# A change to a kernel

A Trainium2 kernel in raw Bass. Each change is traced through the code before it is run; then its result is given, and at the end why.

## The inputs

From the reference program:

~~~python
D_MODEL = 1024
BATCH = 1
SEQ = 2048
DEPTH = 1
DEC_BATCH = 8
DEC_SEQ = 16
PAST_LEN = 1024
CHUNK = 64
HEAD_DIM = 64
N_HEADS_A = 8
N_HEADS_B = 8
WIDTH_A = N_HEADS_A * HEAD_DIM
WIDTH_B = N_HEADS_B * HEAD_DIM
MIX_WIDTH = WIDTH_A + WIDTH_B
Q_BLOCK = 128
LEFT_CHUNKS = 8
LEFT_REACH = LEFT_CHUNKS * CHUNK
BAND = LEFT_REACH + CHUNK
REL_CLIP = 128
D_FF = -(-(8 * D_MODEL) // (3 * 256)) * 256
D_IN = 3 * WIDTH_A + N_HEADS_A + 3 * WIDTH_B
EPS = 1e-6
SCALE = HEAD_DIM ** -0.5
kernel_name = "hymba_fox_chunkband_stream_encoder"
_drawn_inputs = setup_inputs
def setup_inputs(seed: int = 0) -> dict:
    key = jax.random.key(seed)
    ks = jax.random.split(key, 20)
    nrm = jax.random.normal
    f32 = jnp.float32
    b_len = min(LEFT_REACH, PAST_LEN)
    gain = lambda k, n: 1.0 + 0.05 * nrm(k, (DEPTH, n), f32)
    return {
        "x_prompt": nrm(ks[0], (BATCH, SEQ, D_MODEL), f32),
        "x_sample": nrm(ks[1], (DEC_BATCH, DEC_SEQ, D_MODEL), f32),
        "cache_a_k": nrm(ks[2], (DEPTH, DEC_BATCH, PAST_LEN, N_HEADS_A, HEAD_DIM), f32),
        "cache_a_v": nrm(ks[3], (DEPTH, DEC_BATCH, PAST_LEN, N_HEADS_A, HEAD_DIM), f32),
        "cache_a_logf": jax.nn.log_sigmoid(4.0 + nrm(ks[4], (DEPTH, DEC_BATCH, PAST_LEN, N_HEADS_A), f32)),
        "cache_b_k": nrm(ks[5], (DEPTH, DEC_BATCH, b_len, N_HEADS_B, HEAD_DIM), f32),
        "cache_b_v": nrm(ks[6], (DEPTH, DEC_BATCH, b_len, N_HEADS_B, HEAD_DIM), f32),
        "norm_mix_pre": gain(ks[7], D_MODEL),
        "w_in": nrm(ks[8], (DEPTH, D_MODEL, D_IN), f32) * D_MODEL ** -0.5,
        "b_forget": 4.0 + 0.5 * nrm(ks[9], (DEPTH, N_HEADS_A), f32),
        "rel_bias": 0.1 * nrm(ks[10], (DEPTH, N_HEADS_B, 2 * REL_CLIP + 1), f32),
        "gain_out_a": gain(ks[11], WIDTH_A),
        "gain_out_b": gain(ks[12], WIDTH_B),
        "w_out": nrm(ks[13], (DEPTH, MIX_WIDTH, D_MODEL), f32) * MIX_WIDTH ** -0.5,
        "norm_mix_post": gain(ks[14], D_MODEL),
        "norm_ffn_pre": gain(ks[15], D_MODEL),
        "w_gate": nrm(ks[16], (DEPTH, D_MODEL, D_FF), f32) * D_MODEL ** -0.5,
        "w_up": nrm(ks[17], (DEPTH, D_MODEL, D_FF), f32) * D_MODEL ** -0.5,
        "w_down": nrm(ks[18], (DEPTH, D_FF, D_MODEL), f32) * D_FF ** -0.5,
        "norm_ffn_post": gain(ks[19], D_MODEL),
    }
def setup_inputs(seed=0):
    import zlib
    import numpy as np
    out = dict(_drawn_inputs(seed))
    spreads = {}
    factors = {}
    for name, (base, spread) in spreads.items():
        noise = np.random.default_rng([zlib.crc32(name.encode()), seed]).standard_normal(out[name].shape)
        drawn = base * np.exp(spread * noise) if base else spread * noise
        out[name] = __import__('jax').numpy.asarray(drawn.astype(out[name].dtype))
    for name, factor in factors.items():
        out[name] = (out[name] * factor).astype(out[name].dtype)
    return out
~~~

## The kernel

This version passes the check below. Parts that the changes do not touch are left out, as marked.

~~~python
import concourse.bass as bass
from concourse import mybir
from collections import namedtuple
from contextlib import ExitStack
F32 = mybir.dt.float32
F32R = mybir.dt.float32r
ALU = mybir.AluOpType
ACT = mybir.ActivationFunctionType
AX = mybir.AxisListType
ds = bass.ds
P = 128
D = 1024
KD = D // P
SEQ = 2048
NB, NQ = 8, 16
PAST_A, PAST_B = 1024, 512
TOK = SEQ + NB * NQ
NT = TOK // P
H, HD = 8, 64
GW = H * HD
FF = 2816
NJ = FF // P
# ... lines 23 to 27 left out
def f32(ap):
    return ap.bitcast(F32)
class Mem:
    def __init__(self, nc, ctx, tag, keep):
        self.nc, self.ctx, self.tag, self.keep, self.sems = nc, ctx, tag, keep, []
    def sb(self, name, shape, dt=F32):
        return self.ctx.enter_context(self.nc.sbuf_tensor(f"{self.tag}_{name}", shape, dt))
    def ps(self, name, shape):
        return self.ctx.enter_context(self.nc.psum_tensor(f"{self.tag}_{name}", shape, F32))
    def sem(self, name):
        s = self.keep.enter_context(self.nc.semaphore(f"{self.tag}_{name}"))
        self.sems.append(s)
        return s
# ... lines 41 to 58 left out
def front(nc, t, keep, neg_c):
# ... lines 60 to 81 left out
    with ExitStack() as ctx:
# ... lines 83 to 134 left out
        with nc.Block() as block:
            @block.sync
            def _(sp):
                def load_x(c):
                    if c >= NT:
                        return
                    if c >= NX:
                        sp.wait_ge(s_xl, c - NX + 1)
                        sp.wait_ge(s_sq, c - NX + 1)
                    sp.dma_start(xr[c % NX], t["xT"][:, :, c * P:(c + 1) * P]).then_inc(s_xr[c % NX], 16)
# ... lines 145 to 310 left out
            def _(act):
# ... lines 312 to 332 left out
                def evict(q, c):
# ... lines 334 to 338 left out
                    nc.scalar.activation(vo[n % 2][:], pv[n % 2][:, 0:CW], ACT.Copy, scale=rcol[:, c:c + 1]).then_inc(s_ve, 1)
                    if q == 0:
                        nc.scalar.activation(fcol[:, c, :], pv[n % 2][:, CW:WX], ACT.Copy, scale=rcol[:, c:c + 1]).then_inc(s_fe, 1)
                def lf_out(r):
# ... lines 343 to 348 left out
                    nc.scalar.activation(lfc[:, :w], pz[r][0:H, :w], ACT.Copy).then_inc(s_lc, 1)
                    if r < NR - 1:
                        if r >= 1:
                            act.wait_ge(s_scan, r)
                        nc.scalar.activation(nlf[:, :w], pz[r][0:H, :w], ACT.Copy, scale=-1.0).then_inc(s_nl, 1)
# ... lines 354 to 380 left out
            def _(dve):
# ... lines 382 to 431 left out
                def caches():
# ... lines 433 to 437 left out
                    nc.vector.tensor_scalar(css, css, -1.0, None, ALU.mult).then_inc(s_css, 1)
                def z_out(q, i):
# ... lines 440 to 445 left out
                    nc.vector.tensor_tensor(zo[n % NZO][:, :w], pz[b][:, :w], rb[:, t0:t0 + w], ALU.mult).then_inc(s_ze, 1)
# ... lines 447 to 459 left out
                def diagonal(c):
# ... lines 461 to 465 left out
                    nc.vector.tensor_scalar(red[c % 2][:], eye[:], rcol[:, c:c + 1], None, ALU.mult).then_inc(s_dg, 1)
                dve.wait_ge(s_rel, 16)
                nc.vector.tensor_copy(ext[:, 0:P - 1], rel[:, 2 * CLIP:].to_broadcast([H, P - 1])).then_inc(s_ext, 1)
                nc.vector.tensor_copy(ext[:, P - 1:], rel[:, ::-1]).then_inc(s_ext, 1)
                near = PAST_B + NQ - 1 - CLIP
                nc.vector.tensor_copy(ext2[:, 0:near], rel[:, 2 * CLIP:].to_broadcast([H, near])).then_inc(s_ext, 1)
# ... lines 472 to 482 left out
                dve.wait_ge(s_skew, 16 * (P // 16))
                for q in range(NV, NS):
                    for i in range(2 * NBK):
                        z_out(q, i)
                        if i == 3:
                            low(q + 1)
QB = SEQ // P
NPAIR = 2 * H // 2
NST = 2 * NB
NKA, NKB = PAST_A // P, PAST_B // P
def all_jobs():
    out = [("fox", p, i) for p in range(NPAIR // 2) for i in range(QB)]
    band = [("band", p, i) for p in range(NPAIR // 2, NPAIR) for i in range(QB)]
    every = len(band) // NST
    for x, job in enumerate(band):
# ... lines 498 to 501 left out
JOBS = all_jobs()
NJOB = len(JOBS)
PAIR_AT = [JOBS.index(("fox" if p < NPAIR // 2 else "band", p, 0)) for p in range(NPAIR)]
# ... lines 505 to 509 left out
def job_tiles(n):
    kind, p, i = JOBS[n]
    if kind == "stream":
        return list(range(stream_keys(p) + 1))
    return list(range(max(0, i - 4) if kind == "band" else 0, i + 1))
# ... lines 515 to 541 left out
def value_order(order):
# ... lines 543 to 547 left out
            out[n, g] = held[:k]
            held = held[k:] + [(n, g)]
    out["rest"] = held
# ... lines 551 to 557 stand in the diff
    M0 = counted(min(len(job_groups(n)[-1]), 2) for n in range(NJOB) if JOBS[n][0] == "fox")
    ORDER = attend_order()
    VALUES = value_order(ORDER)
# ... lines 561 to 565 left out
    WIDE = PAIR_AT[NPAIR // 2]
# ... lines 567 to 576 left out
        return LONGS[n][0], LONGS[n][1 if len(LONGS[n]) > 1 else 0]
    with ExitStack() as ctx:
        m = Mem(nc, ctx, "att", keep)
# ... lines 580 to 588 stand in the diff
        sx = [m.sb(f"sx{u}", [P, 2, SEQ]) for u in range(NSX)]
        pts = [m.sb(f"pts{u}", [P, 2, 4, P]) for u in range(NPT)]
        ot = m.sb("ot", [P, P])
# ... lines 592 to 604 left out
        S = [[m.ps(f"s{e}{u}", [P, 512]) for u in range(2)] for e in range(2)]
# ... lines 606 to 609 left out
        bt = [sx[u][:, 1, 5 * P:5 * P + LMAX] for u in (1, 0)]
        qr = [sx[u][:, 0, LMAX:LMAX + GW].rearrange("p (c t) -> p c t", c=CH) for u in (1, 0)]
        kn = [sx[2][:, 0, LMAX:LMAX + GW].rearrange("p (c t) -> p c t", c=CH),
# ... lines 613 to 618 stand in the diff
        s_v = [m.sem(f"v{u}") for u in range(2)]
        s_b = [m.sem(f"bias{u}") for u in range(2)]
        s_b0 = m.sem("bias_first")
        s_v0 = m.sem("v_first")
        s_os = [m.sem(f"o_stored{u}") for u in range(NOS)]
        (s_pool, s_mk, s_hi, s_lo, s_sc, s_bi, s_ex, s_tr, s_ca, s_cd, s_pv, s_ot, s_to, s_rc, s_ev, s_es, s_st, s_rd, s_far, s_near, s_brel) = (
            m.sem(n) for n in (
                "pool_consts", "masked_bias", "split_high", "split_low", "scores", "biased", "exp", "turned", "copied_act",
                "copied_dve", "pv", "stream_o", "stream_turned", "recips", "evicted", "stream_evicted", "sums_turned", "recips_stored", "far_in", "near_in", "tables"))
# ... lines 628 to 634 left out
        def fox(p):
            return p < NPAIR // 2
        def rows(p):
            return (0, 128 * p) if fox(p) else (2 * GW, 128 * (p - NPAIR // 2))
        def splits_at(n):
            kind, p, i = JOBS[n]
            return [8 * (p + 1) + i - 4] if kind != "stream" and p + 1 < NPAIR and 4 <= i < 12 else []
# ... lines 642 to 665 left out
        with nc.Block() as block:
            @block.sync
            def _(sp):
                def load_raw(x):
                    p, c = x // 8, CHUNKS[x % 8]
                    base, off = rows(p)
# ... lines 672 to 677 left out
                def load_v(p):
                    u = p % 2
                    if p >= 2:
                        sp.wait_ge(s_pv, T0[PAIR_AT[p - 1]])
                    sp.dma_start(vv[u][:], t["v"][0:SEQ, p * P:(p + 1) * P].rearrange("(a p) c -> p a c", p=P)).then_inc(s_v[u], 16)
                def load_bias(p):
                    u = p % 2
                    if p >= 2:
                        sp.wait_ge(s_bi, 2 * S0[PAIR_AT[p - 1]])
                    for e in range(2):
                        sp.dma_start(bb[u][:, e, :], neg_c[2 * p + e:2 * p + e + 1, :].to_broadcast([P, SEQ])).then_inc(s_b[u], 16)
                def store(n):
                    kind, p, i = JOBS[n]
                    evicted(sp, n)
                    if kind == "stream":
                        band, b = divmod(p, NB)
# ... lines 694 to 697 left out
                def load_queries(band):
                    r0 = band * 2 * GW
                    sp.wait_ge(s_tr, T0[WIDE - 2 + 2 * band])
                    sp.dma_start(qr[band], t["zT"][r0:r0 + GW, SEQ:].rearrange("(c p) t -> p c t", p=P)).then_inc(l_q[band], 16)
                    sp.wait_ge(s_tr, T0[WIDE - 1 + band])
                    sp.dma_start(kn[band], t["zT"][r0 + GW:r0 + 2 * GW, SEQ:].rearrange("(c p) t -> p c t", p=P)).then_inc(l_q[band], 16)
                def load_keys(s):
                    band, b = divmod(s, NB)
                    keys = t["cache_bk"] if band else t["cache_ak"]
                    for h in range(stream_keys(s) // 4):
                        x = HALVES.index((s, h))
                        if x < 2:
                            sp.wait_ge(s_bi, 2 * S0[WIDE])
                        else:
                            ps, ph = HALVES[x - 2]
                            sp.wait_ge(s_sc, S0[STREAM_AT[ps]] + ph + 1)
                        sp.dma_start(kr[x % 2], keys[b][:, :, h * 512:(h + 1) * 512]).then_inc(l_k[x % 2], 16)
                def load_table(s):
                    band, b = divmod(s, NB)
                    if band == 0:
                        if s >= 2:
                            sp.wait_ge(s_bi, 2 * S0[STREAM_AT[s - 2] + 1])
                        else:
                            sp.wait_ge(s_tr, T0[WIDE - 2 + 2 * s])
                        sp.dma_start(bt[s % 2], t["csum"][b * H:(b + 1) * H, None, :].to_broadcast([H, NQ, LMAX])).then_inc(l_b[s % 2], 16)
                    elif b == 0:
                        sp.wait_ge(s_bi, 2 * S0[STREAM_AT[s - 2] + 1])
# ... lines 725 to 730 left out
                def load_values(s):
                    band, b = divmod(s, NB)
                    vals = t["cache_bv"] if band else t["cache_av"]
                    for h in range(stream_keys(s) // 4):
                        x = HALVES.index((s, h))
                        if x < 2:
                            sp.wait_ge(s_bi, 2 * S0[WIDE])
# ... lines 738 to 744 left out
                    sp.dma_start(vnew[0:NQ], t["v"][SEQ + b * NQ:SEQ + (b + 1) * NQ, band * GW:(band + 1) * GW]).then_inc(l_n, 16)
                def load_first(c0, c1, b_sem, v_sem):
                    for e in range(2):
                        sp.dma_start(bb[0][:, e, c0:c1], neg_c[e:e + 1, c0:c1].to_broadcast([P, c1 - c0])).then_inc(b_sem, 16)
# ... lines 749 to 758 left out
                sp.dma_start(far[:], bass.AP(rbd.tensor, rbd.offset + 2 * CLIP, [[0, P], [2 * CLIP + 1, H]]),
                             allow_slow_non_contiguous=True).then_inc(s_far, 16)
                for h in range(H):
                    walk = bass.AP(sk.tensor, sk.offset + h * P * 3 * P + P - 1, [[3 * P - 1, P], [1, 2 * P]])
                    sp.dma_start(brel[:, h, 3 * P:5 * P], walk).then_inc(s_near, 16)
                for n in range(NJOB):
                    kind, p, i = JOBS[n]
                    if kind != "stream" and p + 1 < NPAIR:
# ... lines 767 to 780 left out
                    if n - 1 in STREAM_AT and JOBS[n - 1][1] + 1 < NST:
                        load_values(JOBS[n - 1][1] + 1)
                        if JOBS[n - 1][1] + 2 < NST:
# ... lines 784 to 789 stand in the diff
                sp.wait_ge(s_rc, 1)
                sp.dma_start(recips.rearrange("(u p) q -> p u q", p=P), inverse).then_inc(s_rd, 16)
                for u in range(NOS):
# ... lines 793 to 795 left out
            def _(pool):
# ... lines 797 to 799 left out
                nc.gpsimd.affine_select(out=mask[:], in_=mask[:], compare_op=ALU.is_ge, fill=NEG, base=0,
                                        pattern=[[-1, P]], channel_multiplier=1).then_inc(s_pool, 1)
                nc.gpsimd.affine_select(out=eye[:], in_=eye[:], compare_op=ALU.not_equal, fill=1.0, base=0,
                                        pattern=[[-1, P]], channel_multiplier=1).then_inc(s_pool, 1)
                pool.wait_ge(s_pool, 4)
                def masked(n):
                    kind, p, i = JOBS[n]
# ... lines 807 to 817 left out
                    if 4 <= i < 12:
                        pool.wait_ge(s_bi, 2 * S0[n - 2])
                    if n == 12:
                        pool.wait_ge(s_dc, 1)
                    if i > 12:
                        pool.wait_ge(s_bi, 2 * S0[n])
                    nc.gpsimd.tensor_tensor(out[:, :, w - P:], bb[u][:, :, i * P:(i + 1) * P],
                                            mask[:, None, :].to_broadcast([P, 2, P]), ALU.add).then_inc(s_mk, 1)
# ... lines 826 to 843 left out
                def band_table():
                    pool.wait_ge(s_far, 16)
                    nc.gpsimd.tensor_copy(brel[:, :, 0:3 * P], far[:, :, None].to_broadcast([P, H, 3 * P])).then_inc(s_brel, 1)
# ... lines 847 to 852 left out
                def split(x):
# ... lines 854 to 859 left out
                    if p >= 2:
                        pool.wait_ge(s_sc, S0[PAIR_AT[p - 1]])
                    if c >= 4:
                        nc.gpsimd.tensor_scalar(part[:], part[:], SCALE, None, ALU.mult).then_inc(s_psc, 1)
# ... lines 864 to 885 left out
            def _(pe):
                def stream_score(n, g):
                    s = JOBS[n][1]
                    band, b = divmod(s, NB)
                    k = S0[n] + g
                    c0, w = pieces(s)[g]
                    if g == 0:
                        pe.wait_ge(s_qb, s + 1)
                        pe.wait_ge(l_q[band], 32)
# ... lines 895 to 903 left out
                    last.then_inc(s_sc, 1)
                def score(n, g):
                    kind, p, i = JOBS[n]
# ... lines 907 to 926 left out
                    last.then_inc(s_sc, 1)
# ... lines 928 to 976 left out
                def values(n, g):
                    kind, p, i = JOBS[n]
# ... lines 979 to 1030 left out
            def _(act):
# ... lines 1032 to 1040 left out
                def exps(n, e):
# ... lines 1042 to 1049 left out
                    kind, p, i = JOBS[n]
# ... lines 1051 to 1056 left out
                    nc.scalar.activation(sx[n % NSX][:, e, :w], sx[n % NSX][:, e, :w], ACT.Exp, bias=nm[n % NSX][:, e:e + 1],
                                         scale=-1.0, accum_out=total).then_inc(s_ex, 1)
# ... lines 1059 to 1084 left out
            def _(dve):
# ... lines 1086 to 1119 left out
                def block_queries(s):
                    band, b = divmod(s, NB)
                    if s % NB == 0:
                        dve.wait_ge(l_q[band], 32)
                    if s >= 2:
                        dve.wait_ge(s_sc, S0[STREAM_AT[s - 2] + 1])
# ... lines 1126 to 1130 left out
                def stream_biased(n, g):
# ... lines 1132 to 1134 left out
                    dve.wait_ge(s_sc, k + 1)
# ... lines 1136 to 1147 left out
                def biased(n, g):
                    kind, p, i = JOBS[n]
# ... lines 1150 to 1158 left out
                    dve.wait_ge(s_sc, k + 1)
# ... lines 1160 to 1194 left out
                def stream_outward(n):
# ... lines 1196 to 1201 left out
                    nc.vector.scalar_tensor_tensor(ot[:], po[n % 2][:, 0:P], rc[:], mine[:], ALU.mult, ALU.mult).then_inc(s_ot, 1)
# ... lines 1203 to 1210 left out
                def invert_sums():
                    dve.wait_ge(s_st, 1)
                    dve.wait_ge(s_plo, 8 * (NPAIR - 1))
# ... lines 1214 to 1242 left out
                invert_sums()
                for x in ended:
                    evict(x)
# ... lines 1246 to 1251 stand in the diff
        w = max(w for _, w in TWIN)
        first = ctx.enter_context(nc.sbuf_tensor("ahead_first", [P, KD * 2 * w], F32))
        second = ctx.enter_context(nc.sbuf_tensor("ahead_second", [P, 2 * KD * P], F32))
        self.hidden = first[:].rearrange("p (k t) -> p k t", k=KD)
        self.weights = second[:].rearrange("p (a k c) -> p a k c", a=2, k=KD)
        self.act = first[:, 0:NJ * P].rearrange("p (j t) -> p j t", j=NJ)
        self.down = [first[:, NJ * P + 512 * u:NJ * P + 512 * (u + 1)] for u in range(4)]
# ... lines 1259 to 1266 stand in the diff
    s_ahead = m.sem("ahead")
    s_gains = m.sem("gains_late")
    st1 = [m.sem(f"x1_stored{u}") for u in range(3)]
    sth = [m.sem(f"h_stored{u}") for u in range(2)]
    (s_g, s_wh, s_wl, s_c, s_on, s_sq, s_q1, s_q2, s_st, s_var, s_r, s_oh, s_ol, s_y, s_ta, s_yb, s_s1, s_v1, s_r1, s_y1, s_x1,
# ... lines 1272 to 1274 left out
    return (l_w, l_o, l_r, l_x, s_ahead, s_gains, st1, sth, s_g, s_wh, s_wl, s_c, s_on, s_sq, s_q1, s_q2, s_st, s_var, s_r, s_oh, s_ol,
            s_y, s_ta, s_yb, s_s1, s_v1, s_r1, s_y1, s_x1, s_s2, s_v2, s_r2, s_h, s_th, s_ht)
class Arena:
    def __init__(self, nc, ctx, tag, size):
        self.nc, self.tag = nc, tag
        self.base = -(-nc.sbuf_base // 32) * 32
        ctx.enter_context(nc.sbuf_tensor(f"{tag}_arena", [P, size // 4], F32))
    def at(self, name, shape, dt, offset):
        return self.nc.alloc_sbuf_tensor_at(f"{self.tag}_{name}", shape, dt, offset=self.base + offset)
XB = 4 * (KD // 2) * max(w for _, w in TWIN)
AT_WH, AT_WL, AT_SUMS = (0, 28672), (10240, 38912), 20480
AT_V, AT_RAW, AT_SR, AT_X = 49152, 57344, 65536, 83008
AT_P = AT_X + 14 * XB
# ... lines 1288 to 1294 stand in the diff
    def at(name, shape, dt, offset):
        return nc.alloc_sbuf_tensor_at(f"mix_{name}", shape, dt, offset=base + offset)
    def row(name, offset):
        return at(name, [P, D], F32, offset)
# ... lines 1299 to 1302 left out
    wh = at("wh", [P, KD, D], F32R, AT_X)
    wl = at("wl", [P, KD, D], F32R, AT_X + 32768)
# ... lines 1305 to 1312 left out
    x1 = [row(f"x1{u}", (AT_RAW + 4096, AT_WL[1] + 2048, AT_P + 384)[u]) for u in range(3)]
    y = [row(f"y{u}", (AT_WH[1] + 4096, AT_WH[0] + 4096)[u]) for u in range(2)]
    xr = [row(f"xr{u}", (AT_V, AT_WH[1], AT_SUMS + 4096)[u]) for u in range(3)]
# ... lines 1316 to 1322 stand in the diff
    s1, r1, s2, r2 = ([tiny(f"{n}{u}", 1) for u in range(2)] for n in ("s1", "r1", "s2", "r2"))
    (X0, X1), (Y0, Y1), (Z0, Z1), (W0, W1) = bank
    py = [[X0, Y0], [Z0, W0]]
    ph = [X1, Y1]
    pq = Z1
    (l_w, l_o, l_r, l_x, s_ahead, s_gains, st1, sth, s_g, s_wh, s_wl, s_c, s_on, s_sq, s_q1, s_q2, s_st, s_var, s_r, s_oh, s_ol,
     s_y, s_ta, s_yb, s_s1, s_v1, s_r1, s_y1, s_x1, s_s2, s_v2, s_r2, s_h, s_th, s_ht) = sems
# ... lines 1330 to 1333 left out
    def sync(sp):
        def load_o(x):
            if x >= 3:
                sp.wait_ge(s_ol, x - 2)
                sp.wait_ge(s_sq, x - 2)
            sp.dma_start(o[x % 3][:], mixed(t)[x]).then_inc(l_o[x % 3], 16)
        def load_recips(x):
            if x * P >= SEQ:
                return
            if x >= 2:
                sp.wait_ge(s_on, x - 1)
            for e in range(2):
                rows = recips[(2 * x + e) * KD:(2 * x + e + 1) * KD, :]
                sp.dma_start(rs[x % 2][64 * e:64 * e + 64], rows[None].to_broadcast([64, KD, P])).then_inc(l_r[x % 2], 16)
        def load_x(x):
            if x >= 3:
                sp.wait_ge(s_x1, x - 2)
            sp.dma_start(xr[x % 3][:], t["x"][x * P:(x + 1) * P, :]).then_inc(l_x[x % 3], 16)
        def load_ahead():
# ... lines 1353 to 1355 left out
                sp.wait_ge(sth[u], 16 * len(range(u, tiles, 2)))
            sp.dma_start(ahead.weights, t["w_gu"][0]).then_inc(s_ahead, 16)
            for c in range(0, KD, KD // 2):
# ... lines 1359 to 1374 stand in the diff
            sp.wait_ge(s_x1, x + 1)
            sp.dma_start(t["x1"][x * P:(x + 1) * P, :], x1[x % 3][:]).then_inc(st1[x % 3], 16)
        def store_h(x):
            sp.wait_ge(s_ht, x + 1)
            sp.dma_start(t["hT"][:, :, x * P:(x + 1) * P], ht[x % 2][:]).then_inc(sth[x % 2], 16)
        for x in range(NT):
            if real(x + 1):
                load_x(x + 1)
            if real(x + 3):
                load_o(x + 3)
                load_recips(x + 3)
# ... lines 1386 to 1392 left out
    def scalar(act):
        def high(x):
# ... lines 1395 to 1397 left out
            nc.scalar.activation(oh[x % 2][:], o[x % 3][:], ACT.Copy).then_inc(s_oh, 1)
# ... lines 1399 to 1403 left out
        def group_a(x, c):
# ... lines 1405 to 1408 left out
            nc.scalar.activation(ta[c][:], py[c][0][:], ACT.Copy, scale=r[x % 2][:, 0:1]).then_inc(s_ta, 1)
# ... lines 1410 to 1415 left out
        def second_sum(x):
# ... lines 1417 to 1420 left out
            nc.scalar.activation(h[x % 2][:], x1[x % 3][:], ACT.Square, accum_out=s2[x % 2][:]).then_inc(s_s2, 1)
        def hidden(x):
# ... lines 1423 to 1425 left out
            nc.scalar.activation(h[x % 2][:], x1[x % 3][:], ACT.Copy, scale=r2[x % 2][:, 0:1]).then_inc(s_h, 1)
        for e in range(2):
            rows = recips[e * KD:(e + 1) * KD, :]
# ... lines 1429 to 1436 stand in the diff
                squares(0)
        for x in range(NT - 1):
            high(x + 1)
# ... lines 1440 to 1448 left out
    def gpsimd(pool):
# ... lines 1450 to 1453 left out
        nc.gpsimd.affine_select(out=eye[:], in_=eye[:], compare_op=ALU.not_equal, fill=1.0, base=0,
                                pattern=[[-1, P]], channel_multiplier=1).then_inc(s_c, 1)
        pool.wait_ge(s_c, 4)
        def scaled(x):
# ... lines 1458 to 1464 left out
            nc.gpsimd.tensor_tensor(o[x % 3][:], o[x % 3][:], rs[x % 2][:], ALU.mult).then_inc(s_on, 1)
# ... lines 1466 to 1473 left out
        for sem in later:
# ... lines 1475 to 1494 left out
    def tensor(pe):
# ... lines 1496 to 1509 left out
        def product(x, c, g):
# ... lines 1511 to 1514 left out
            for k in range(g * HK, (g + 1) * HK):
                if x == 0 and c == 0:
                    pe.wait_ge(s_wl, k + 1)
# ... lines 1518 to 1536 left out
    def vector(dve):
# ... lines 1538 to 1547 left out
        def variance(x):
# ... lines 1549 to 1552 left out
            nc.vector.tensor_scalar(ss[x % 2][:], pq[:, c0:c0 + 4].rearrange("p (g n) -> p g n", g=2)[:, :, 0], 1.0 / GW, EPS,
                                    ALU.mult, ALU.add).then_inc(s_var, 1)
        def group_b(x, c):
# ... lines 1556 to 1559 left out
            nc.vector.scalar_tensor_tensor(y[x % 2][:, c * HALF:(c + 1) * HALF], py[c][1][:], r[x % 2][:, 1:2], ta[c][:],
                                           ALU.mult, ALU.add).then_inc(s_yb, 1)
        def hidden(x):
# ... lines 1563 to 1565 left out
            for c in range(2):
                last = nc.vector.tensor_tensor(ht[x % 2][:, 4 * c:4 * c + 4, :],
                                               ph[c][:].rearrange("p (k t) -> p k t", k=4),
                                               g_ffn[:, 4 * c:4 * c + 4, None].to_broadcast([P, 4, P]), ALU.mult)
            last.then_inc(s_ht, 1)
        def resid(x):
            dve.wait_ge(s_s1, x + 1)
            nc.vector.tensor_scalar(s1[x % 2][:], s1[x % 2][:], 1.0 / D, EPS, ALU.mult, ALU.add).then_inc(s_v1, 1)
        def resid_add(x):
            dve.wait_ge(s_r1, x + 1)
            nc.vector.scalar_tensor_tensor(y[x % 2][:], y[x % 2][:], r1[x % 2][:, 0:1], g_post[:], ALU.mult, ALU.mult).then_inc(s_y1, 1)
# ... lines 1577 to 1581 left out
            nc.vector.tensor_tensor(x1[x % 3][:], y[x % 2][:], xr[x % 3][:], ALU.add).then_inc(s_x1, 1)
        def second(x):
            dve.wait_ge(s_s2, x + 1)
            nc.vector.tensor_scalar(s2[x % 2][:], s2[x % 2][:], 1.0 / D, EPS, ALU.mult, ALU.add).then_inc(s_v2, 1)
# ... lines 1586 to 1595 stand in the diff
            if real(x - 1):
                group_b(x - 1, 1)
            variance(x)
# ... lines 1599 to 1610 left out
def up_sems(m):
    st = [m.sem(f"a_stored{u}") for u in range(2)]
    l_w = [m.sem(f"weights{u}") for u in range(2)]
    h0, ht, h3, h6, l0, lt, l3, l6 = (m.sem(f"w_{a}_{b}") for a in ("high", "low") for b in ("first", "sums", "lower", "up"))
# ... lines 1615 to 1617 left out
    return (st, l_w, h0, ht, h3, h6, l0, lt, l3, l6, l_h, s_t, s_sp, s_sd, s_hh, s_hl, s_pr, s_p1, s_add, s_g1, s_g2, s_a), m.sems
def down_sems(m, st_y):
    l_d = [m.sem(f"down_weights{u}") for u in range(8)]
    s_first = m.sem("first_high")
    s_low = m.sem("a_low_pool")
    l_x = [m.sem(f"x1{u}") for u in range(2)]
    (l_a, s_g, s_wh, s_wl, s_used, s_ah, s_al, s_y, s_ev, s_ss, s_vv, s_rr, s_sc, s_out, s_pw) = (m.sem(n) for n in (
# ... lines 1625 to 1631 stand in the diff
    NX = 7
    HALF = 512
    NM = 2 * NT
    NPY = 4
    LATE_W = 16
    act_t = nc.dram_tensor("mid_act", (P, NJ, TOK), F32, kind="Internal").ap()
    with ExitStack() as ctx:
        m = Mem(nc, ctx, "ffn", None)
        arena = Arena(nc, ctx, "ffn", FFN_BYTES)
        at = arena.at
        wr = [ahead.weights, at("wr1", [P, 2, KD, P], F32, AT_RAW)[:]]
        tr = at("tr", [P, 4, HK, P], F32, AT_SUMS)
        wh = [at(f"wh{u}", [P, 5, HK, P], F32R, AT_WH[u]) for u in range(2)]
        wl = [at(f"wl{u}", [P, 5, HK, P], F32R, AT_WL[u]) for u in range(2)]
        vh = at("vh", [P, 2, HK, P], F32R, AT_V)
        vl = at("vl", [P, 2, HK, P], F32R, AT_V + 4096)
        hr = ahead.hidden
        sr = at("sr", [P, 3, HK, WM], F32, AT_SR)
        hh = [at(f"hh{x}", [P, HK, WM], F32R, AT_X + 2 * XB * x) for x in range(NX)]
        hl = [at(f"hl{x}", [P, HK, WM], F32R, AT_X + 2 * XB * x + XB) for x in range(NX)]
        p1, u2, u3, c22, c21, c12, sg = (at(name, [P, WM], F32, AT_P + 1472 * k) for k, name in enumerate((
            "p1", "u2", "u3", "c22", "c21", "c12", "sg")))
# ... lines 1654 to 1660 stand in the diff
            if j < 4:
                return AT_SR + 4096 * j
            if j < 7:
                return (AT_SUMS + 2048, AT_RAW, AT_RAW + 4096)[j - 4]
            return AT_X + 4096 * (j - 7)
        dr = ahead.down
        NW = len(dr)
        dh = [at(f"dh{j}", [P, HALF], F32R, down_at(j)) for j in range(NJ)]
        dl = [at(f"dl{j}", [P, HALF], F32R, down_at(j) + 2048) for j in range(NJ)]
        ar = ahead.act
# ... lines 1671 to 1674 left out
        x1 = ahead.resid
        g_post = [at("g_post0", [P, HALF], F32, AT_SUMS + 6144), at("g_post1", [P, HALF], F32, AT_V + 6144)]
# ... lines 1677 to 1681 left out
        py = [b[0] for b in bank]
        def slot(q):
            return q if q < 4 else (q - 4) % NW
        def landed(q):
            return 16 if q < 4 else 16 * ((q - 4) // NW + 1 + (slot(q) < 4))
# ... lines 1687 to 1702 left out
        with nc.Block() as block:
            @block.sync
            def _(sp):
                def weights(n):
# ... lines 1707 to 1713 left out
                    sp.dma_start(wr[n % 2], t["w_gu"][n % NJ]).then_inc(l_w[n % 2], 16)
# ... lines 1715 to 1724 left out
                def down_weights(q):
                    if q >= 2 * NJ:
                        return
                    c, j = divmod(q, NJ)
                    if 4 <= q < 8:
                        sp.wait_ge(s_wl, q - 3)
                    if q >= 12:
                        sp.wait_ge(s_wl, q - NW + 1)
                    sp.dma_start(dr[slot(q)], t["w_dn"][j][:, c * HALF:(c + 1) * HALF]).then_inc(l_d[slot(q)], 16)
# ... lines 1734 to 1743 left out
                def resid(i):
                    if i >= 2:
                        sp.wait_ge(st_y[i % 2], 16 * (i // 2))
                    sp.dma_start(x1[i % 2], t["x1"][i * P:(i + 1) * P, :]).then_inc(l_x[i % 2], 16)
                store_x1, store_h = mix.sync(sp)
                store_x1(NT - 2)
                store_h(NT - 3)
                sp.wait_ge(mix.s_yb, 2 * NT)
                sp.wait_ge(mix.st1[0], 16 * len(range(0, NT, 3)))
# ... lines 1753 to 1756 left out
                for n in range(NU):
                    p, j = divmod(n, NJ)
                    weights(n + 2)
                    if n == NU - 8:
# ... lines 1761 to 1764 left out
                        for q in range(4):
                            down_weights(q)
                    if n == NU - 2:
                        for q in range(4, 8):
                            down_weights(q)
                        for sem in (l6, l3, l0):
                            sp.wait_ge(sem, NU - 1)
                        sp.wait_ge(s_t, 4 * (NU - 1))
# ... lines 1773 to 1782 stand in the diff
                            sp.wait_ge(mix.sth[u], 16 * len(range(u, NT, 2)))
                        hidden(p + 1)
                    store(n)
                up_done(sp)
                for c in range(2):
                    sp.dma_start(g_post[c][:], t["g_fpost"][:, c * HALF:(c + 1) * HALF].to_broadcast([P, HALF])).then_inc(s_g, 16)
                for q in range(NJ, NJ + NW):
                    down_weights(q)
                for u in range(2):
                    sp.wait_ge(st[u], 16 * (NU // 2))
                for n in range(NM):
                    c, i = divmod(n, NT)
                    acts(n + 2)
                    if n == NT - 1:
                        for q in range(NJ + NW, 2 * NJ):
                            down_weights(q)
                        sp.wait_ge(s_wl, 2 * NJ)
                        for u in range(3):
                            sp.wait_ge(mix.st1[u], 16 * len(range(u, NT, 3)))
                        resid(0)
                    if c == 1:
                        if i + 1 < NT:
                            resid(i + 1)
                        if i < NT - 1:
                            sp.wait_ge(s_sc, 2 * i + 2)
                            sp.dma_start(t["y"][i * P:(i + 1) * P, :], x1[i % 2]).then_inc(st_y[i % 2], 16)
                            continue
                        for x in range(2):
                            cs = slice(x * HALF, (x + 1) * HALF)
                            sp.wait_ge(s_sc, 2 * i + 1 + x)
                            sp.dma_start(t["y"][i * P:(i + 1) * P, cs], x1[i % 2][:, cs]).then_inc(st_y[i % 2], 16)
# ... lines 1814 to 1816 left out
            def _(pool):
# ... lines 1818 to 1848 left out
                pool.wait_ge(mix.s_x1, NT - 2)
                pool.wait_ge(mix.s_ahead, 48)
# ... lines 1851 to 1876 left out
            def _(pe):
# ... lines 1878 to 1915 left out
                for n in range(NU):
                    for x in range(NX):
                        if n == 0:
                            if x < 5 and x != 3:
                                pe.wait_ge((mix.s_ta, mix.s_yb, mix.s_ta, None, mix.s_yb)[x], 2 * NT - (x < 2))
                            if x == 4:
                                turn_h(NT - 1)
                        if n == 1 and x == 0:
                            pe.wait_ge(mix.s_ht, NT)
# ... lines 1925 to 2109 left out
            def _(dve):
# ... lines 2111 to 2160 left out
                def add_rows(i):
# ... lines 2162 to 2165 left out
                    nc.vector.scalar_tensor_tensor(x1[u][:, 0:HALF], ys[:, i, :], rr[:, i:i + 1], x1[u][:, 0:HALF], ALU.mult,
                                                   ALU.add).then_inc(s_sc, 1)
                    dve.wait_ge(s_ev, n + 1)
                    nc.vector.scalar_tensor_tensor(x1[u][:, HALF:], yo[u][:], rr[:, i:i + 1], x1[u][:, HALF:], ALU.mult,
                                                   ALU.add).then_inc(s_sc, 1)
# ... lines 2171 to 2174 left out
                dve.wait_ge(mix.s_sq, NT)
                dve.wait_ge(mix.s_on, NT)
                dve.wait_ge(mix.s_ahead, 48)
# ... lines 2178 to 2197 left out
                dve.wait_ge(mix.st1[2], 16 * len(range(2, NT, 3)))
                dve.wait_ge(mix.s_h, NT - 2)
                dve.wait_ge(mix.s_th, NT - 1)
                dve.wait_ge(mix.sth[1], 16 * len(range(1, NT, 2)))
                for n in range(NU):
# ... lines 2203 to 2235 left out
                    if n == 0:
# ... lines 2237 to 2240 left out
                        dve.wait_ge(mix.st1[1], 16 * len(range(1, NT, 3)))
                        dve.wait_ge(mix.s_th, NT)
# ... lines 2243 to 2273 left out
                    if n == 0:
                        dve.wait_ge(mix.sth[0], 16 * len(range(0, NT, 2)))
                    if n >= 2:
                        dve.wait_ge(st[u], 16 * (n // 2))
                    nc.vector.tensor_tensor(ao[u][:, 0:w], sg[:, :w], c12[:, :w], ALU.mult).then_inc(s_a, 1)
                    dve.wait_ge(s_g2, n + 1)
                    nc.vector.tensor_tensor(ao[u][:, w:2 * w], c21[:, :w], c22[:, :w], ALU.mult).then_inc(s_a, 1)
# ... lines 2281 to 2302 left out
def encoder(nc, t):
    neg_c = nc.dram_tensor("mid_neg_c", (H, SEQ), F32, kind="Internal").ap()
    recips = nc.dram_tensor("mid_recips", (2 * H * QB, P), F32, kind="Internal").ap()
    with ExitStack() as late:
        fresh = Mem(nc, None, "mix", late)
        mix = mix_sems(fresh)
# ... lines 2309 to 2318 stand in the diff
def kernel(**inputs):
    import numpy as np
    import concourse.bacc as bacc
# ... lines 2322 to 2324 left out
    x = np.concatenate([a["x_prompt"].reshape(-1, D), a["x_sample"].reshape(-1, D)])
# ... lines 2326 to 2335 left out
    data = {
# ... lines 2337 to 2348 left out
        "g_mix": feature_column(np.concatenate([a["gain_out_a"][0], a["gain_out_b"][0]])),
        "g_ffn": feature_column(a["norm_ffn_pre"][0]),
# ... lines 2351 to 2367 left out
    keep = min(PAST_B, SEQ)
# ... lines 2369 to 2373 left out
~~~

## The check

Each version is built for the chip and then run in the instruction-level simulator with its race detector on. The run must end, and the outputs must be finite and agree with the reference within bounds. A version can fail by a data race, a semaphore race, a deadlock, NaN or inf, wrong values, a read of memory that it has not written, or a refusal by the build. The simulator fills memory that was never written with NaN and refuses most reads of bytes that still belong to an earlier tile.

## Change 1, to the kernel above

~~~diff
--- before.py
+++ after.py
@@ -551,7 +551,7 @@
     return out
 def turn_list(order):
     return [(n, g) for what, n, g in order if what == "turn"]
-def attend(nc, t, keep, neg_c, recips):
+def attend(nc, t, keep, neg_c, recips, l_wout):
     T0 = counted(len(job_groups(n)) for n in range(NJOB))
     S0 = counted(score_count(n) for n in range(NJOB))
     E0 = counted(1 if is_stream(n) else 2 for n in range(NJOB))
@@ -580,9 +580,13 @@
         brel = m.sb("brel", [P, H, 5 * P])
         far = m.sb("far", [P, H])
         raw = [m.sb(f"raw{u}", [P, 512]) for u in range(NRAW)]
+        at_kh = nc.sbuf_base
         kh = [m.sb(f"kh{u}", [P, SEQ], F32R) for u in range(2)]
+        at_kl = nc.sbuf_base
         kl = [m.sb(f"kl{u}", [P, SEQ], F32R) for u in range(2)]
+        at_qh = nc.sbuf_base
         qh = [m.sb(f"qh{u}", [P, SEQ], F32R) for u in range(2)]
+        at_ql = nc.sbuf_base
         ql = [m.sb(f"ql{u}", [P, SEQ], F32R) for u in range(2)]
         vv = [m.sb(f"vv{u}", [P, QB, P]) for u in range(2)]
         bb = [m.sb(f"bb{u}", [P, 2, SEQ]) for u in range(2)]
@@ -613,6 +617,8 @@
               sx[2][:, 1, 5 * P + GW:5 * P + 2 * GW].rearrange("p (c t) -> p c t", c=CH)]
         vnew = sx[2][:, 1, 5 * P:5 * P + GW]
         qb = [sx[2][:, 1, 5 * P + 2 * GW + P * u:5 * P + 2 * GW + P * (u + 1)].rearrange("p (c q) -> p c q", c=CH) for u in range(2)]
+        w_at = [at_kh, at_qh + 4 * D, at_kl + 4 * D, at_ql + 4 * D]
+        w_first = [nc.alloc_sbuf_tensor_at(f"att_w_first{k}", [P, D], F32, offset=w_at[k]) for k in range(4)]
         own = mb[:, 0, 0:GW]
         inverse = raw[0][:, 0:2 * P].rearrange("p (u q) -> p u q", u=2)
         s_raw = [m.sem(f"raw{u}") for u in range(NRAW)]
@@ -784,6 +790,9 @@
                             load_table(JOBS[n - 1][1] + 2)
                     if n >= 1:
                         store(n - 1)
+                    if kind == "band" and p == NPAIR - 1 and 4 <= i < 8:
+                        sp.wait_ge(s_sc, S0[PAIR_AT[NPAIR - 1]])
+                        sp.dma_start(w_first[i - 4][:], t["w_out"][i - 4]).then_inc(l_wout[i - 4], 16)
                     if kind != "stream" and p + 1 < NPAIR and 2 <= i < 10:
                         load_raw(8 * (p + 1) + i - 2)
                 store(NJOB - 1)
@@ -1246,6 +1255,7 @@
                 for x in VALUES["rest"]:
                     if last_of(*x):
                         evict(x[0])
+    return w_first
 TWIN = [(0, 362), (724, 362), (1448, 364)]
 class Ahead:
     def __init__(self, nc, ctx):
@@ -1259,8 +1269,7 @@
         self.down += [second[:, 512 * u:512 * (u + 1)] for u in range(4)]
         self.resid = [second[:, u * D:(u + 1) * D] for u in range(2)]
 def mix_sems(m):
-    NW = 4
-    l_w = [m.sem(f"w{u}") for u in range(NW)]
+    l_w = [m.sem(f"w{u}") for u in range(KD)]
     l_o = [m.sem(f"o{u}") for u in range(3)]
     l_r = [m.sem(f"recips{u}") for u in range(2)]
     l_x = [m.sem(f"x{u}") for u in range(3)]
@@ -1288,7 +1297,7 @@
 AT_AO = AT_P + 7 * 1472
 FFN_BYTES = AT_AO + 16 * max(w for _, w in TWIN)
 MixStage = namedtuple("MixStage", "sync scalar gpsimd tensor vector s_ahead s_on s_sq s_st s_y s_ta s_yb s_var s_x1 s_h s_th s_ht st1 sth")
-def mix_out(nc, t, sems, later, ahead, recips, base, bank):
+def mix_out(nc, t, sems, later, ahead, recips, base, bank, w_first):
     HALF = 512
     NW = 4
     HK = KD // 2
@@ -1316,7 +1325,7 @@
     h = [row(f"h{u}", (AT_WL[1] + 6144, AT_P + 4480)[u]) for u in range(2)]
     ht = [at(f"ht{u}", [P, KD, P], F32, (AT_AO, AT_V + 4096)[u]) for u in range(2)]
     g_post = row("g_post", AT_WH[1] + 8192)
-    wr = [x1[0], x1[1], x1[2], y[0]]
+    wr = w_first + [x1[0], x1[1], x1[2], y[1]]
     eye = at("eye", [P, P], F32, AT_AO + 4096)
     g_mix, g_ffn, ones, power = tiny("g_mix", KD), tiny("g_ffn", KD), tiny("ones", 2), tiny("power", 2)
     ss, r = ([tiny(f"{n}{u}", 2) for u in range(2)] for n in ("ss", "r"))
@@ -1359,16 +1368,14 @@
                 sp.dma_start(ahead.hidden[:, c:c + KD // 2, :2 * w], t["hT"][:, c:c + KD // 2, t0:t0 + 2 * w]).then_inc(s_ahead, 16)
         load_o(0)
         sp.dma_start(g_mix[:], t["g_mix"]).then_inc(s_g, 16)
-        for k in range(KD):
-            if k >= NW:
-                sp.wait_ge(s_wl, k - NW + 1)
-            sp.dma_start(wr[k % NW][:], t["w_out"][k]).then_inc(l_w[k % NW], 16)
-            if k == 3:
-                load_o(1)
-                load_recips(1)
-                load_x(0)
-                sp.dma_start(g_ffn[:], t["g_ffn"]).then_inc(s_gains, 16)
-                sp.dma_start(g_post[:], t["g_post"].to_broadcast([P, D])).then_inc(s_gains, 16)
+        for k in range(NW, KD):
+            sp.dma_start(wr[k][:], t["w_out"][k]).then_inc(l_w[k], 16)
+        load_o(1)
+        load_recips(1)
+        sp.wait_ge(s_wl, NW)
+        load_x(0)
+        sp.dma_start(g_ffn[:], t["g_ffn"]).then_inc(s_gains, 16)
+        sp.dma_start(g_post[:], t["g_post"].to_broadcast([P, D])).then_inc(s_gains, 16)
         load_o(2)
         load_recips(2)
         def store_x1(x):
@@ -1429,8 +1436,8 @@
             act.dma_start(rs[0][64 * e:64 * e + 64], rows[None].to_broadcast([64, KD, P])).then_inc(l_r[0], 16)
         act.wait_ge(s_g, 16)
         for k in range(KD):
-            act.wait_ge(l_w[k % NW], 16 * (k // NW + 1))
-            nc.scalar.activation(wh[:, k, :], wr[k % NW][:], ACT.Copy, scale=g_mix[:, k:k + 1]).then_inc(s_wh, 1)
+            act.wait_ge(l_w[k], 16)
+            nc.scalar.activation(wh[:, k, :], wr[k][:], ACT.Copy, scale=g_mix[:, k:k + 1]).then_inc(s_wh, 1)
             if k == 3:
                 high(0)
             if k == 5:
@@ -1586,10 +1593,11 @@
         dve.wait_ge(s_g, 16)
         for k in range(KD):
             dve.wait_ge(s_wh, k + 1)
-            nc.vector.scalar_tensor_tensor(wl[:, k, :], wr[k % NW][:], g_mix[:, k:k + 1], f32(wh[:, k, :]), ALU.mult,
+            nc.vector.scalar_tensor_tensor(wl[:, k, :], wr[k][:], g_mix[:, k:k + 1], f32(wh[:, k, :]), ALU.mult,
                                            ALU.subtract).then_inc(s_wl, 1)
             if k == 3:
                 low(0)
+        dve.wait_ge(s_wl, KD)
         group_sum(0)
         dve.wait_ge(s_gains, 32)
         for x in range(NT - 1):
@@ -1625,7 +1633,7 @@
         "act_in", "gain", "down_high", "down_low", "down_used", "a_high", "a_low", "down_products", "evicted", "squares", "var", "rms",
         "scaled", "out", "power"))
     return (l_d, s_first, s_low, l_x, st_y, l_a, s_g, s_wh, s_wl, s_used, s_ah, s_al, s_y, s_ev, s_ss, s_vv, s_rr, s_sc, s_out, s_pw), m.sems
-def output_and_ffn(nc, t, mix_sem, up, down, ahead, recips):
+def output_and_ffn(nc, t, mix_sem, up, down, ahead, recips, w_first):
     HK = KD // 2
     WM = max(w for _, w in TWIN)
     NU = len(TWIN) * NJ
@@ -1654,7 +1662,7 @@
         ao = [at(f"ao{u}", [P, 2 * WM], F32, AT_AO + 8 * WM * u) for u in range(2)]
         bank = [[m.ps(f"{b}{u}", [P, 512]) for u in range(2)] for b in "xyzw"]
         X, Y, Z, W = bank
-        mix = mix_out(nc, t, mix_sem, up[-1] + down[-1], ahead, recips, arena.base, bank)
+        mix = mix_out(nc, t, mix_sem, up[-1] + down[-1], ahead, recips, arena.base, bank, w_first)
         (st, l_w, h0, ht, h3, h6, l0, lt, l3, l6, l_h, s_t, s_sp, s_sd, s_hh, s_hl, s_pr, s_p1, s_add, s_g1, s_g2, s_a) = up[0]
         (l_d, s_first, s_low, l_x, st_y, l_a, s_g, s_wh, s_wl, s_used, s_ah, s_al, s_y, s_ev, s_ss, s_vv, s_rr, s_sc, s_out, s_pw) = down[0]
         def down_at(j):
@@ -1773,10 +1781,8 @@
                         for q in range(8, 12):
                             down_weights(q)
                     if n == NU - 1:
-                        for q in range(12, 18):
-                            down_weights(q)
                         acts(1)
-                        for q in range(18, NJ):
+                        for q in range(12, NJ):
                             down_weights(q)
                     if j == 2 and p + 1 < len(TWIN):
                         for u in range(2):
@@ -2309,10 +2315,10 @@
         st_y = [fresh.sem(f"y_stored{u}") for u in range(2)]
         with ExitStack() as keep:
             front(nc, t, keep, neg_c)
-            attend(nc, t, keep, neg_c, recips)
+            w_first = attend(nc, t, keep, neg_c, recips, mix[0])
         up, down = up_sems(Mem(nc, None, "up", late)), down_sems(Mem(nc, None, "down", late), st_y)
         ahead = Ahead(nc, late)
-        output_and_ffn(nc, t, mix, up, down, ahead, recips)
+        output_and_ffn(nc, t, mix, up, down, ahead, recips, w_first)
 _SCRATCH = {"fT": (H, TOK), "csum": (NB * H, PAST_A + NQ), "skew": (H, P, 3 * P), "skew2": (H, NQ, PAST_B + 2 * NQ),
             "mixT": (D, TOK), "x1": (TOK, D), "hT": (P, KD, TOK)}
 _OUTPUTS = {"y": (TOK, D), "zT": (4 * GW, TOK), "v": (TOK, 2 * GW), "lfT": (H, TOK)}
~~~

### Trace

1. Hunks in order:
- `attend` gains `l_wout` and returns `w_first`.
- `at_kh`, `at_kl`, `at_qh`, `at_ql` record addresses between allocations.
- Four `[P, D]` F32 views `w_first` are placed over the kh/kl/qh/ql area.
- Sync issues four `w_out` loads during band pair 7, at i = 4..7.
- `mix_sems` makes `l_w` with KD = 8 semaphores instead of 4.
- `mix_out` uses `wr = w_first + [x1[0], x1[1], x1[2], y[1]]`. Its sync loads only k = 4..7, then o(1) and recips(1), then waits for `s_wl` 4 before x(0), g_ffn and g_post.
- ACT and DVE index `wr[k]`, and ACT waits `l_w[k]` 16. DVE gains `dve.wait_ge(s_wl, KD)`.
- At NU - 1, `acts(1)` moves ahead of down weights 12..17.
- The signatures and calls pass `w_first`, and `mix[0]`.

2. Names and operands. `mix_sems` returns `l_w` first, so `mix[0]` is the eight-element list. `l_wout[i - 4]` uses 0..3 and the mix loads use 4..7. Each semaphore receives one +16 and is waited at 16. The list sum joins four handles with four handles. The activation and the scalar_tensor_tensor still read F32 `[P, D]` from SBUF, with the same shape and engine as before. These semaphores live in `late`, made before `attend`, so closing `keep` does not release them. They are not in `later`, which is `up[-1] + down[-1]`.

3. Where the views lie in attend. `m = Mem(...)` is directly followed by `brel`, so the offsets from base B are brel 20480 bytes, far 32, then NRAW raw buffers of 2048. Each kh/kl/qh/ql group is 2 x 8192 = 16384. The views start at K, K + 36864, K + 20480 and K + 53248, where K = at_kh. Each is 4096 long. They lie in kh[0] (first half), qh[0] (second half), kl[0] (second half) and ql[0] (second half). All are in the u = 0 buffers.

4. Is anything still using u = 0 buffers when the DMAs write? Pair 6 has u = 0 and pair 7 has u = 1. The new wait is `sp.wait_ge(s_sc, S0[PAIR_AT[NPAIR - 1]])`. The code numbers scores `k = S0[n] + g`, so that value covers every score of jobs before pair 7's first, all of pair 6 included. PE completion of those scores follows the splits that made their operands. Pair 7's splits go to u = 1, and there is no pair 8. `load_keys` and `load_values` wait on `s_bi, 2 * S0[WIDE]`, the end of the fox bias. That points at the bias buffers for stream data, while bt and qr are slices of sx. The exact `kr` line is left out. No printed line uses kh[0] late.

5. Can this added wait hang? At the job of i = 4, `store(n - 1)` precedes it and waits on eviction of a pair-7-era job. Its scores come after the counted ones, so the wait is already met. The loads are four, one each for i = 4, 5, 6 and 7.

6. Geometry against the mix stage. Ahead takes 8 * 728 * 4 = 23296 plus 8192, so 31488 bytes, and the arena begins at B + 31488. With NRAW = 4 as a trial, K = B + 28704. The views then have arena offsets -2784..1312, 34080..38176, 17696..21792 and 50464..54560. The real NRAW is in a left-out line.

7. Which printed buffers does that touch? xr[0] is at 49152..53248 and overlaps the view for k = 3. g_post at 36864..40960 and y[0] at 32768..36864 overlap the view for k = 1. Is xr[0] loaded while the view is read? `sp.wait_ge(s_wl, NW)` stands before `load_x(0)` and both gain loads. s_wl at 4 means DVE finished with wr[0..3], and each DVE step waited for ACT's `s_wh`. This ordering closes both overlaps. y[0] is written by `group_b`, after all weights.

8. wr[4..7] are 61440..65536, 40960..45056, AT_P + 384, and y[1] at 4096..8192. With the trial NRAW none meets a view. Using y[1] rather than y[0] fits the y[0] overlap. wh and wl start at AT_X = 83008, above every view. The first view reaches into `ahead.weights`, whose load comes only after `sth` waits in `load_ahead`.

9. The placement of o, oh, ol and rs is in lines 1305 to 1312, left out. `load_o(0)`, `load_o(1)` and `load_recips(1)` run before the s_wl wait, so an overlap there would be a race. The printed lines neither show one nor exclude one.

10. Removed waits. The old loop waited `s_wl` k - 3 for k = 4..7, because buffers were reused; now every k has its own buffer. The last old wait, s_wl >= 4, stood before o(2) and recips(2). The new one has the same value and position. load_x(0) formerly had no such wait and now has one. There is no cycle: s_wl 4 needs only k = 0..3, g_mix and wh, all issued earlier, plus `high(0)` on ACT and o(0), also issued earlier.

11. First reuse of wr[4..7] as x1 and y[1]. The added DVE wait for s_wl 8 precedes `group_sum(0)` and every later DVE write. A semaphore wait is what the Trainium skill asks for between dependent Vector instructions, and here it covers reads before rewrites. ACT reads are covered through s_wh.

12. The `acts(1)` move. `ahead.act` takes 11264 bytes of `first` and four down slots take 8192, so 19456 of 23296, leaving no room for a second tile in `first`. `acts(1)` therefore probably waits until act tile 0 is split. Could that split need down weights 12 or later? Weights 0..11 are issued by then; q = 12 waits s_wl >= 5. If the split stood behind weight 12 on ACT or DVE, sync would hang. The order is in left-out lines, as is the wait in `acts`. The printed lines give no such dependence. The destinations are disjoint from the `down` slots, so the swap alone makes no overlap.

13. Space and semaphores. The views are overlays and add no bytes. Four more semaphores are added; the printed mix list gives about 51, and the whole total cannot be formed.

14. Weighing. No fault is shown. The riskiest new access is the load of w_first into kh[0]..ql[0] and its later sharing with xr[0] and g_post. It is closed by the s_sc wait and `sp.wait_ge(s_wl, NW)`. The open risks are a hidden early overlap (race) and the `acts(1)` order (hang). The forecast is a pass.

Verdict before the run: it passes the check (chance of passing: 70 in 100).

### Result

The version passed the check.

## Why change 1 passed

A near version failed with a data race:

~~~text
RaceCondition: Single-core race (core 0)
READ(att_w_first3_5692) without proper synchronization with prior op WRITE(mix_y0_20931) that updates mix_w3 to 32, but this READ only waited on mix_w3 >= 16. The prior op is SDMA packets on HWDGE queue of SP (qSPDynamicHW) engines 0,1,2,3,4,5,6,7,8,9,10,11,12,13,14,15 (#538 on engine 0).
Prior Instruction I-21020 :  SP DMACopy out=[dt.float32@mix_y0_20931_set:[[1024, 128], [1, 1024]]] in=[dt.float32@in_w_out_set+917504:[[1024, 128], [1, 1024]]] queue=qSPDynamicHW mode=Copy oob_is_err=True cce_op=AluOpType.bypass single_packet=False ant_dge_precooked=True  update:S[mix_w3]+=16
[cut]
~~~

From that version to this one (the hunks that bear on the fault; 4 others are left out):

~~~diff
--- before.py
+++ after.py
@@ -618,5 +618,5 @@
         vnew = sx[2][:, 1, 5 * P:5 * P + GW]
         qb = [sx[2][:, 1, 5 * P + 2 * GW + P * u:5 * P + 2 * GW + P * (u + 1)].rearrange("p (c q) -> p c q", c=CH) for u in range(2)]
-        w_at = [at_kh + 4 * WSKIP, at_kl + 4 * WSKIP, at_qh, at_qh + 4 * D]
+        w_at = [at_kh, at_qh + 4 * D, at_kl + 4 * D, at_ql + 4 * D]
         w_first = [nc.alloc_sbuf_tensor_at(f"att_w_first{k}", [P, D], F32, offset=w_at[k]) for k in range(4)]
         own = mb[:, 0, 0:GW]
@@ -1270,6 +1270,5 @@
         self.resid = [second[:, u * D:(u + 1) * D] for u in range(2)]
 def mix_sems(m):
-    NW = 4
-    l_w = [m.sem(f"w{u}") for u in range(NW)]
+    l_w = [m.sem(f"w{u}") for u in range(KD)]
     l_o = [m.sem(f"o{u}") for u in range(3)]
     l_r = [m.sem(f"recips{u}") for u in range(2)]
@@ -1327,5 +1326,5 @@
     ht = [at(f"ht{u}", [P, KD, P], F32, (AT_AO, AT_V + 4096)[u]) for u in range(2)]
     g_post = row("g_post", AT_WH[1] + 8192)
-    wr = w_first + [x1[0], x1[1], x1[2], y[0]]
+    wr = w_first + [x1[0], x1[1], x1[2], y[1]]
     eye = at("eye", [P, P], F32, AT_AO + 4096)
     g_mix, g_ffn, ones, power = tiny("g_mix", KD), tiny("g_ffn", KD), tiny("ones", 2), tiny("power", 2)
@@ -1371,5 +1370,5 @@
         sp.dma_start(g_mix[:], t["g_mix"]).then_inc(s_g, 16)
         for k in range(NW, KD):
-            sp.dma_start(wr[k][:], t["w_out"][k]).then_inc(l_w[k % NW], 16)
+            sp.dma_start(wr[k][:], t["w_out"][k]).then_inc(l_w[k], 16)
         load_o(1)
         load_recips(1)
@@ -1438,5 +1437,5 @@
         act.wait_ge(s_g, 16)
         for k in range(KD):
-            act.wait_ge(l_w[k % NW], 16 * (k // NW + 1))
+            act.wait_ge(l_w[k], 16)
             nc.scalar.activation(wh[:, k, :], wr[k][:], ACT.Copy, scale=g_mix[:, k:k + 1]).then_inc(s_wh, 1)
             if k == 3:
~~~

The riskiest place is the eight w_out tiles: four land during `attend`, four in the mix stage, with no wait on sync before the last four. Here `l_w` has KD = 8 semaphores, so `act.wait_ge(l_w[k], 16)` counts one load only. `wr[7]` is y[1], at arena bytes 4096..8192. On a trial NRAW of 4, no view meets those bytes.

The near version had a weakness, an overlap that no wait ordered. Loads 3 and 7 both raised `mix_w3`, and load 7 wrote `mix_y0` (32768..36864). Its `w_first3` sat at `at_qh + 4 * D`, on the same trial 34080..38176, so on that trial the two overlap, and the reported race shows that they do share bytes. The message fits: ACT read w_first3 after `mix_w3 >= 16`, while the y0 write takes it to 32. The message does not name the reader's engine or the shared bytes.

Deciding rules: a read must be ordered with every write to its bytes (message). Two DMAs in flight on one semaphore can fill each other's count (skill page on DMA). Here the view over y[0] is k = 1's. The added `sp.wait_ge(s_wl, NW)` guards x(0) and g_post, which overlap the views on that trial.

The trace in hindsight. Steps 7, 8 and 10 decided it: overlaps located, the `s_wl` wait placed, one buffer per k. Step 2 noted one +16 per semaphore. Step 13's "about 51" recounts to 50: 23 in the printed lists and single names, plus 27 in the two tuple lines; the verdict does not rest on it. The other byte figures recount correctly. Step 10 is false in one detail: `s_wl` 4 does not need `high(0)` or o(0), because ACT issues the k = 3 activation before `high(0)` and DVE issues its k = 3 step before `low(0)`; the absence of a cycle stands. Step 7's list of overlaps is incomplete: ht[1] at 53248..57344 also meets the view for k = 3 on the trial, but DVE writes it in `hidden(1)`, long after the weights are split. Steps 6 to 8 rested on a guessed NRAW, step 4 on the unprinted `kr` placement, step 9 on lines 1305 to 1312, and step 12 on the unprinted order of splits. The pass settles steps 9 and 12 for the simulator: no early overlap race and no hang from `acts(1)`. The chip was not run.

To carry over. When a weight load is moved into an earlier stage over another stage's memory, place every view in bytes against each buffer loaded before its last read, and where a wait counts one load only, let no other load in flight with it raise the same semaphore.
